# Attention-half RMS statistics in the hybrid trunk: token sum of squares taken by a strided reduce and a ones matmul in place of transposing the outputs

A Trainium2 kernel in raw Bass, reviewed for correctness before it was run.

## The reference

~~~python
import math
import jax, jax.numpy as jnp
from jax import lax
import numpy as np
D_MODEL = 1024
BATCH = 1
SEQ = 1024
DEPTH = 1
CHUNK = 64
D_MIX = D_MODEL
D_A = D_MIX // 2
H_A = 4
C_A = D_A // H_A
MIX_BLOCK = 128
D_B = D_MIX - D_A
HEAD_DIM = 64
H_B = D_B // HEAD_DIM
KV_B = 2
GQA = H_B // KV_B
WINDOW = 128
WIN_CHUNKS = WINDOW // CHUNK
N_BUCKETS = 32
MAX_DISTANCE = 128
IN_WIDTH = 2 * D_A + D_B + 2 * KV_B * HEAD_DIM
D_FF = -(-8 * D_MODEL // (3 * 256)) * 256
EPS = 1e-6
NEG = -1e30
kernel_name = "hybrid_sgu_swa_sink_t5_trunk"
def rms_norm(x, g):
    xf = x.astype(jnp.float32)
    y = xf * lax.rsqrt(jnp.mean(xf * xf, axis=-1, keepdims=True) + EPS)
    return (y * g.astype(jnp.float32)).astype(x.dtype)
def layer_norm(x, g, b):
    xf = x.astype(jnp.float32)
    mu = jnp.mean(xf, axis=-1, keepdims=True)
    var = jnp.mean(jnp.square(xf - mu), axis=-1, keepdims=True)
    y = (xf - mu) * lax.rsqrt(var + EPS)
    return (y * g.astype(jnp.float32) + b.astype(jnp.float32)).astype(x.dtype)
def t5_bucket(rel):
    nb = N_BUCKETS // 2
    bucket = (rel > 0).astype(jnp.int32) * nb
    n = jnp.abs(rel)
    max_exact = nb // 2
    large = max_exact + (jnp.log(jnp.maximum(n, 1).astype(jnp.float32) / max_exact)
                         / math.log(MAX_DISTANCE / max_exact) * (nb - max_exact)).astype(jnp.int32)
    large = jnp.minimum(large, nb - 1)
    return bucket + jnp.where(n < max_exact, n, large)
def spatial_gating(u, v, ln_g, ln_b, w_s, b_s):
    B, S, _ = v.shape
    u = jax.nn.gelu(u)
    v = layer_norm(jax.nn.gelu(v), ln_g, ln_b)
    vb = v.reshape(B, S // MIX_BLOCK, MIX_BLOCK, H_A, C_A)
    chunk_id = jnp.arange(MIX_BLOCK) // CHUNK
    mask = chunk_id[:, None] >= chunk_id[None, :]
    w = jnp.where(mask[None], w_s, jnp.zeros_like(w_s))
    mixed = jnp.einsum('hpq,bnqhc->bnphc', w, vb) + b_s.T[None, None, :, :, None]
    return u * mixed.reshape(B, S, D_A)
def window_sink_attention(q, k, v, sinks, rel_bias):
    B, S = q.shape[:2]
    NC = S // CHUNK
    W = WIN_CHUNKS * CHUNK
    qc = q.reshape(B, NC, CHUNK, KV_B, GQA, HEAD_DIM)
    def band(t):
        tc = t.reshape(B, NC, CHUNK, KV_B, HEAD_DIM)
        tp = jnp.pad(tc, ((0, 0), (WIN_CHUNKS - 1, 0), (0, 0), (0, 0), (0, 0)))
        return jnp.concatenate([tp[:, s:s + NC] for s in range(WIN_CHUNKS)], axis=2)
    kb, vb = band(k), band(v)
    logits = jnp.einsum('bnqkgd,bnjkd->bnkgqj', qc, kb,
                        preferred_element_type=jnp.float32) * (HEAD_DIM ** -0.5)
    qpos = jnp.arange(CHUNK)[:, None]
    jpos = jnp.arange(W)[None, :]
    rel = jpos - (WIN_CHUNKS - 1) * CHUNK - qpos
    bias = rel_bias[t5_bucket(rel)].astype(jnp.float32)
    bias = bias.transpose(2, 0, 1).reshape(KV_B, GQA, CHUNK, W)
    key_abs = jnp.arange(NC)[:, None] * CHUNK + jpos - (WIN_CHUNKS - 1) * CHUNK
    valid = key_abs >= 0
    logits = jnp.where(valid[None, :, None, None, None, :], logits + bias, NEG)
    sink = sinks.astype(jnp.float32).reshape(1, 1, KV_B, GQA, 1, 1)
    m = jnp.maximum(jnp.max(logits, axis=-1, keepdims=True), sink)
    p = jnp.exp(logits - m)
    denom = jnp.sum(p, axis=-1, keepdims=True) + jnp.exp(sink - m)
    out = jnp.einsum('bnkgqj,bnjkd->bnqkgd', (p / denom).astype(v.dtype), vb)
    return out.reshape(B, S, H_B * HEAD_DIM)
def setup_inputs(seed: int = 0) -> dict:
    key = jax.random.key(seed)
    ks = jax.random.split(key, 18)
    f32 = jnp.float32
    nrm = lambda k, shape, s: jax.random.normal(k, shape, f32) * s
    return {
        "x": nrm(ks[0], (BATCH, SEQ, D_MODEL), 1.0),
        "mix_norm_g": 1.0 + nrm(ks[1], (DEPTH, D_MODEL), 0.05),
        "w_in": nrm(ks[2], (DEPTH, D_MODEL, IN_WIDTH), D_MODEL ** -0.5),
        "sgu_ln_g": 1.0 + nrm(ks[3], (DEPTH, D_A), 0.05),
        "sgu_ln_b": nrm(ks[4], (DEPTH, D_A), 0.02),
        "sgu_w": nrm(ks[5], (DEPTH, H_A, MIX_BLOCK, MIX_BLOCK), MIX_BLOCK ** -0.5),
        "sgu_b": 1.0 + nrm(ks[6], (DEPTH, H_A, MIX_BLOCK), 0.1),
        "sinks": nrm(ks[7], (DEPTH, H_B), 0.5),
        "rel_bias": nrm(ks[8], (N_BUCKETS, H_B), 0.5),
        "group_norm_g": 1.0 + nrm(ks[9], (DEPTH, D_MIX), 0.05),
        "w_out": nrm(ks[10], (DEPTH, D_MIX, D_MODEL), D_MIX ** -0.5),
        "ffn_norm_g": 1.0 + nrm(ks[11], (DEPTH, D_MODEL), 0.05),
        "w_gate": nrm(ks[12], (DEPTH, D_MODEL, D_FF), D_MODEL ** -0.5),
        "w_up": nrm(ks[13], (DEPTH, D_MODEL, D_FF), D_MODEL ** -0.5),
        "w_down": nrm(ks[14], (DEPTH, D_FF, D_MODEL), D_FF ** -0.5),
        "final_norm_g": 1.0 + nrm(ks[15], (D_MODEL,), 0.05),
    }
def reference(x, mix_norm_g, w_in, sgu_ln_g, sgu_ln_b, sgu_w, sgu_b, sinks, rel_bias,
              group_norm_g, w_out, ffn_norm_g, w_gate, w_up, w_down, final_norm_g):
    B, S, _ = x.shape
    splits = [D_A, 2 * D_A, 2 * D_A + D_B, 2 * D_A + D_B + KV_B * HEAD_DIM]
    for l in range(DEPTH):
        h = rms_norm(x, mix_norm_g[l])
        proj = h @ w_in[l]
        u_a, v_a, q, k, v = jnp.split(proj, splits, axis=-1)
        y_a = spatial_gating(u_a, v_a, sgu_ln_g[l], sgu_ln_b[l], sgu_w[l], sgu_b[l])
        y_b = window_sink_attention(q.reshape(B, S, H_B, HEAD_DIM),
                                    k.reshape(B, S, KV_B, HEAD_DIM),
                                    v.reshape(B, S, KV_B, HEAD_DIM),
                                    sinks[l], rel_bias)
        y_a = rms_norm(y_a, group_norm_g[l, :D_A])
        y_b = rms_norm(y_b, group_norm_g[l, D_A:])
        x = x + jnp.concatenate([y_a, y_b], axis=-1) @ w_out[l]
        h = rms_norm(x, ffn_norm_g[l])
        x = x + (jax.nn.silu(h @ w_gate[l]) * (h @ w_up[l])) @ w_down[l]
    return rms_norm(x, final_norm_g)
_drawn_inputs = setup_inputs
def setup_inputs(seed=0):
    import zlib
    import numpy as np
    out = dict(_drawn_inputs(seed))
    spreads = {}
    factors = {'sgu_ln_g': 11.454, 'sgu_ln_b': 27.865, 'sinks': 46.696, 'sgu_b': 3.105}
    for name, (base, spread) in spreads.items():
        noise = np.random.default_rng([zlib.crc32(name.encode()), seed]).standard_normal(out[name].shape)
        drawn = base * np.exp(spread * noise) if base else spread * noise
        out[name] = __import__('jax').numpy.asarray(drawn.astype(out[name].dtype))
    for name, factor in factors.items():
        out[name] = (out[name] * factor).astype(out[name].dtype)
    return out
~~~

## The kernel before

This version passed the check below.

Parts that the change does not touch are left out, as marked.

~~~python
import concourse.bass as bass
from concourse import mybir
from contextlib import ExitStack
def bucket_runs(chunk, window, n_buckets, max_distance):
    nb = n_buckets // 2
    exact = nb // 2
    assert max_distance == exact * 2 ** ((nb - exact) // 2)
    def bucket(rel):
        n = abs(rel)
        far = n if n < exact else min(exact + (n * n // (exact * exact)).bit_length() - 1, nb - 1)
        return (nb if rel > 0 else 0) + far
    runs = []
    for at, rel in enumerate(range(1 - window, chunk)):
        if runs and runs[-1][0] == bucket(rel):
            runs[-1][2] = at + 1
        else:
            runs.append([bucket(rel), at, at + 1])
    return runs
def hybrid_trunk_layer(nc, x, xT, mix_gT, w_in, sgu_ln_g, sgu_ln_b, sgu_w, sgu_b, sinks, rel_bias,
                       group_norm_g, w_out, ffn_norm_g, w_gate, w_up, w_down, final_norm_g, out):
    F32, F32R = mybir.dt.float32, mybir.dt.float32r
    ALU, ACT, AX = mybir.AluOpType, mybir.ActivationFunctionType, mybir.AxisListType
    P = 128
    ROWS, D = x.shape
    T = ROWS // P
    K = D // P
    DA = sgu_ln_g.shape[0]
    HA = sgu_w.shape[0]
    NBUCK, HB = rel_bias.shape
    DH = (D - DA) // HB
    KV = 2
    G = HB // KV
    CH = 64
    NCH = ROWS // CH
    WIN = 2 * CH
    KW = CH + P
    FT = w_gate.shape[1] // P
    IT = FT // 2
    HALF = ROWS // 2
    EPS, NEG = 1e-6, -1e30
    SCALE = DH ** -0.5
    C = 512
    HT = T // 2
    assert T == 8 and K == 8 and HA == 4 and G == 4 and D == 2 * C and DA == C
    BASE = -(-(nc.sbuf_usable_end - nc.sbuf_bytes_remaining) // 64) * 64
# ... lines 46 to 73 left out
    NV = K + 2 * HA
    vecs, ones = at("vecs", 206, [NV, P]), at("ones", 206.5, [P, P])
    qT = [at("qT0", 168, [P, NCH // 2, G, CH]), at("qT1", 0, [P, NCH // 2, G, CH])]
    V2 = at("V2", 176, [P, NCH, KV, DH])
    bias = at("bias", 188, [P, KV, 2, WIN])
    S = at("S", 8, [P, KV, 2, 2, WIN])
    pT = at("pT", 12, [P, 2, C])
    yb = [at(f"yb{s}", 16 + 4 * s, [P, 2, G, P], F32R) for s in range(2)]
    yb_raw = at("yb_raw", 24, [P, G, P])
    ya = at("ya", 96, [P, T, 2, HA, P], F32R)
    woA_hi, woA_lo = at("woA_hi", 64, [P, HA, D], F32R), at("woA_lo", 80, [P, HA, D], F32R)
    woB_hi, woB_lo = at("woB_hi", 32, [P, G, D], F32R), at("woB_lo", 48, [P, G, D], F32R)
    woB_raw = [at(f"woB_raw{j}", 144 + 4 * j, [P, D]) for j in range(4)]
    xr = [at(f"xr{s}", a, [P, D]) for s, a in enumerate((160, 164, 26))]
    x2n = at("x2n", 196.25, [P, D])
    ffn_gB = at("ffn_gB", 202, [P, D])
    x2_sq_last = at("x2_sq_last", 16, [P, D])
    QT = HT
    B11 = at("B11", 128, [P, QT, 2, 4, P], F32R)
# ... lines 93 to 96 left out
    COMBO_RAW = {"T1": T14_raw[:, :, 0], "T4": T14_raw[:, :, 1], "T2": T23_raw[:, :, 0], "T3": T23_raw[:, :, 1], "B22": B22_raw[:]}
    COMBO_LO = {"T1": T14_lo[:, :, 0], "T4": T14_lo[:, :, 1], "T2": T23_lo[:, :, 0], "T3": T23_lo[:, :, 1], "B22": B22_lo[:]}
    COMBO_HI = {n: at(n + "_hi", a, [P, QT, 4, P], F32R)[:] for n, a in (("T2", 8), ("T1", 16), ("T3", 32), ("T4", 40), ("B22", 48))}
    COMBO_HI.update(B11=B11[:, :, 0], B21=B21[:, :, 0])
    COMBO_LO.update(B11=B11[:, :, 1], B21=B21[:, :, 1])
    LO_AT = {"P1": (168, 172), "P2": (176, 180), "P3": (184, 186), "P4": (88, 92), "P5": (72, 76), "P6": (64, 68), "P7": (80, 84)}
    HI_AT = {"P1": (170, 174), "P2": (178, 182), "P3": (202, 204), "P4": (90, 94), "P5": (74, 78), "P6": (66, 70), "P7": (82, 86)}
# ... lines 104 to 113 left out
    WQ = C // 2
    wd = at("wd", 162, [P, 4, WQ])
    SLOTS_AT = (128, 136, 144, 152, 64, 72, 80, 112, 120, 88, 96, 104)
    NSLOT = len(SLOTS_AT)
# ... lines 118 to 123 left out
    Y = at("Y", 32, [P, T, D])
    fin_g = at("fin_g", 168, [P, D])
    junk = at("junk", 172, [P, D])
    c0 = [0]
    def cols(n):
        c0[0] += n
        assert c0[0] <= 256
        return small[:, c0[0] - n:c0[0]]
    gains = cols(NV)
    grp_g, ln_g, ln_b = gains[:, 0:K], gains[:, K:K + HA], gains[:, K + HA:NV]
    ssq_x, ms_x, rstd_x = cols(T), cols(T), cols(T)
    st_v, mv_v, ms_v, rstd_v = cols(6), cols(2 * T), cols(T), cols(T)
    ssq_ya, ssqA, msA, rA = cols(HA * T), cols(T), cols(T), cols(T)
    ssqB, msB, rB = cols(T), cols(T), cols(T)
    sinks_rep, neg_sink = cols(HB), cols(HB)
    smax, neg_m, sink_d, den, sink_e, den_all, rden = (cols(HB) for _ in range(7))
    minus_half, mix_g = cols(T), cols(K)
    late = at("late", 207, [P, 64])
    ssq2, ms2, rstd2 = late[:, 0:T], late[:, T:2 * T], late[:, 2 * T:3 * T]
    ssq_f, ms_f, rstd_f = late[:, 3 * T:4 * T], late[:, 4 * T:5 * T], late[:, 5 * T:6 * T]
    ssq_h, ms_h = late[:, 6 * T:6 * T + HT], late[:, 6 * T + HT:7 * T]
    bias_dram = nc.dram_tensor("bias_by_offset", [CH, HB, KW], F32, kind="Internal")
    x2_dram = nc.dram_tensor("x2_rows", [T, P, D], F32, kind="Internal")
    a_dram = {n: nc.dram_tensor(f"act_{n}", [IT, P, C], F32, kind="Internal") for n in ("A11", "A12", "A22", "S1", "S2", "S3", "S4")}
    wT_dram = nc.dram_tensor("w_down_T", [IT, 4, P, C], F32, kind="Internal")
# ... lines 149 to 156 left out
    COL = {"k": 2 * DA + HB * DH, "v": 2 * DA + HB * DH + KV * DH}
    ITEMS = ["k", "v", "u0", "u1", "u2", "u3", "A0", "A1", "A2", "q0", "A3", "q1", "q2", "q3"]
    SLOT = {"k": 0, "v": 1, "u0": 2, "u1": 3, "u2": 0, "u3": 1, "q0": 2, "q1": 3, "q2": 0, "q3": 1}
    UNITS = [(c, h) for c in ("k", "v", "u0", "u1", "u2", "u3") for h in range(2)]
    UNITS += [(f"q{t}", h) for h in range(2) for t in range(G)]
    FREE = {"u2": 2, "u3": 4, "q0": 6, "q1": 8, "q2": 10, "q3": 12}
    NI, NU0, NQ0, NQ1 = len(ITEMS), 4, 12, 16
    NU = len(UNITS)
    PR = ("P1", "P2", "P6", "P5", "P7", "P3", "P4")
    OPENS = ("P1", "P2", "P5")
    ROWS_OF = {"P1": "B11", "P2": "B21", "P3": "B22", "P4": "T4", "P5": "T1", "P6": "T2", "P7": "T3"}
    IDX = {(p, m): 2 * n + m for n, p in enumerate(PR) for m in range(2)}
    NP = 2 * len(PR)
    PREP = [[("P1", 0), ("P1", 1), ("P2", 0), ("P6", 0), ("P2", 1), ("P6", 1)] + [(p, m) for p in ("P5", "P4", "P7", "P3") for m in range(2)]]
    PREP += [[(p, m) for p in ("P1", "P2", "P6", "P4", "P5", "P7", "P3") for m in range(2)]] * (IT - 1)
    SUMS = [[(n, m) for n in order for m in range(2)] for order in [("S1", "S2", "S4", "S3")] + [("S1", "S2", "S3", "S4")] * (IT - 1)]
    WD_AT = [[0]] + [[2 * i - 1, 2 * i] for i in range(1, IT - 1)] + [[2 * IT - 3, 2 * IT - 2, 2 * IT - 1]]
    OUT = [(0, 0), (0, 1)] + [u for r in range(T - 1) for u in ((r + 1, 0), (r + 1, 1), (r, 2), (r, 3))] + [(T - 1, 2), (T - 1, 3)]
# ... lines 175 to 178 left out
    COMBOS = ("T1", "T3", "B22", "T4")
    BANK_A = ((3, 4), (2, 7))
    BANK_B, BANK_C = (5, 6), (0, 1)
    DOWN_BANK = {"P1": (2, 7, 5, 6), "P2": (3, 4, 0, 1)}
    DOWN_BANK.update(P6=DOWN_BANK["P1"], P7=DOWN_BANK["P1"], P4=DOWN_BANK["P1"], P5=DOWN_BANK["P2"], P3=DOWN_BANK["P2"])
    DOWN_A = {"P1": "A11", "P2": "A12", "P3": "S4", "P4": "A22", "P5": "S1", "P6": "S2", "P7": "S3"}
    DOWN_T = {"P5": 1, "P6": 3, "P7": 0, "P4": 2}
    DOWN_W = {"P1": (0, 0), "P2": (1, 0), "P3": (1, 1)}
    DOWN_Y = {"P1": (0, 0), "P2": (0, 0), "P6": (0, 1), "P5": (HT, 1), "P7": (HT, 1), "P3": (0, 1), "P4": (HT, 0)}
    STEPS = [(p, j) for p in PR for j in range(IT)]
    NSTEP = len(STEPS)
    AHEAD = 5
# ... lines 191 to 198 left out
    WARM = 15
    ROOT_BANK, MIX_BANK = (2, 7), (3, 6)
    STORES = [[slice(0, D)]] * (T - 1) + [[slice(0, C), slice(C, D)]]
    with ExitStack() as ctx:
        ps = ctx.enter_context(nc.psum_tensor("ps", [P, 8, C], F32))
        def sem(name):
            return ctx.enter_context(nc.semaphore(name))
# ... lines 206 to 215 left out
        LOADED = [16 if k == 0 else 32 for k in range(K)]
# ... lines 217 to 219 left out
        raw_in = [sem(f"raw_in{s}") for s in range(2)]
        item_hi, item_split, unit_done, unit_out = (sem(n) for n in ("item_hi", "item_split", "unit_done", "unit_out"))
        mix_done, ya_mixed, u_ready, ya_mul, ya_hi_ready, ya_ready, ya_T, ya_squared, ssqA_ready, msA_ready, rA_ready = (
            sem(n) for n in ("mix_done", "ya_mixed", "u_ready", "ya_mul", "ya_hi_ready", "ya_ready", "ya_T", "ya_squared",
                             "ssqA_ready", "msA_ready", "rA_ready"))
        vwin_T, vwin_ready = sem("vwin_T"), sem("vwin_ready")
        logits_done, s_added, s_max, negm_ready, sinkd_ready, p_ready, sinke_ready, den_ready, rden_ready, pn_ready = (
            sem(n) for n in ("logits_done", "s_added", "s_max", "negm_ready", "sinkd_ready", "p_ready", "sinke_ready",
                             "den_ready", "rden_ready", "pn_ready"))
        p_T, pT_ready, pv_done, ybraw_ready, yb_hi_ready, yb_ready, yb_T, yb_squared, msB_ready, rB_ready = (
            sem(n) for n in ("p_T", "pT_ready", "pv_done", "ybraw_ready", "yb_hi_ready", "yb_ready", "yb_T", "yb_squared",
                             "msB_ready", "rB_ready"))
        woB_hi_ready, woB_split = sem("woB_hi_ready"), sem("woB_split")
        xr_in = [sem(f"xr_in{s}") for s in range(3)]
        x2_stored = [sem(f"x2_stored{s}") for s in range(3)]
        out_done, out_added, x2_sq, ms2_ready, rstd2_ready, x2n_ready, h2_T, h2_ready = (
            sem(n) for n in ("out_done", "out_added", "x2_sq", "ms2_ready", "rstd2_ready", "x2n_ready", "h2_T",
                             "h2_ready"))
        A11_in, A12_in, A2_in = ([sem(f"{n}_in{m}") for m in range(2)] for n in ("A11", "A12", "A2"))
        w_hi_ready, w_split, w_summed = sem("w_hi_ready"), sem("w_split"), sem("w_summed")
# ... lines 240 to 253 left out
        def _(sp):
# ... lines 255 to 278 left out
            for k in range(K):
                sp.dma_start(wv_raw[k // 2][:, k % 2, :], w_in_k[:, k, DA:2 * DA]).then_inc(block_in[k] if k else wv0_in, 16)
                xT_load(0, k)
            sp.dma_start(rel_rep[:].rearrange("p b h -> p (b h)"),
                         rel_bias.rearrange("b h -> (b h)").partition_broadcast(CH)).then_inc(rel_in, 16)
            sp.dma_start(vecs[0:HA, :], group_norm_g[0:DA].rearrange("(k p) -> k p", p=P)).then_inc(setup_in, 16)
            sp.dma_start(vecs[HA:K, :].rearrange("t (g d) -> t g d", g=KV),
                         group_norm_g[DA:D].rearrange("(g t d) -> t g d", g=KV, t=G)).then_inc(setup_in, 16)
            sp.dma_start(vecs[K:K + HA, :], sgu_ln_g.rearrange("(k p) -> k p", p=P)).then_inc(setup_in, 16)
            sp.dma_start(vecs[K + HA:NV, :], sgu_ln_b.rearrange("(k p) -> k p", p=P)).then_inc(setup_in, 16)
# ... lines 289 to 481 left out
        def _(pool):
            nc.gpsimd.memset(ident[:], 0.0).then_inc(ident_set, 1)
            nc.gpsimd.memset(minus_half, -0.5).then_inc(consts_ready, 1)
            pool.wait_ge(ident_set, 1)
            nc.gpsimd.affine_select(out=ident[:], in_=ident[:], compare_op=ALU.not_equal, fill=1.0, base=0,
                                    pattern=[[-1, P]], channel_multiplier=1).then_inc(ident_ready, 1)
            def root(src, ms, dst, n, mse, done, value):
                nc.gpsimd.tensor_scalar(ms, src, 1.0 / n, EPS, ALU.mult, ALU.add).then_inc(mse, 1)
                pool.wait_ge(mse, value)
                nc.gpsimd.tensor_tensor(dst, ms, minus_half[:, 0:dst.shape[1]], ALU.pow).then_inc(done, 1)
            def x_roots(h):
                cs = slice(HT * h, HT * h + HT)
                pool.wait_ge(x_sq, HT * h + HT)
                root(ssq_x[:, cs], ms_x[:, cs], rstd_x[:, cs], D, x_mse, x_rstd, h + 1)
            def v_root(r):
                pool.wait_ge(v_stats, r + 1)
                nc.gpsimd.tensor_scalar(ms_v[:, r:r + 1], mv_v[:, 2 * r + 1:2 * r + 2], EPS, None, ALU.add).then_inc(v_mse, 1)
                pool.wait_ge(v_mse, r + 1)
                nc.gpsimd.tensor_tensor(rstd_v[:, r:r + 1], ms_v[:, r:r + 1], minus_half[:, 0:1], ALU.pow).then_inc(v_rstd, 1)
            pool.wait_ge(consts_ready, 1)
            nc.gpsimd.memset(ones[:], 1.0).then_inc(zero_ready, 1)
            nc.gpsimd.memset(kT[:, 0:CH], 0.0).then_inc(zero_ready, 1)
            nc.gpsimd.memset(vT[:, 0:CH], 0.0).then_inc(zero_ready, 1)
            pool.wait_ge(rel_in, 16)
            runs = bucket_runs(CH, WIN, NBUCK, 128)
# ... lines 507 to 519 left out
            def w_sum(i, n, m):
                sub = nc.gpsimd.tensor_tensor
                if n == "S1":
                    pool.wait_ge(A2_in[m], 32 * (i + 1))
                    if i:
                        pool.wait_ge(prod_done, done_at(i - 1, "P5", m))
                    sub(w_r["P5", m][:], A21s[m][:], A22s[m][:], ALU.add).then_inc(w_summed, 1)
                elif n == "S2":
                    if i:
# ... lines 529 to 536 left out
                        pool.wait_ge(prod_done, done_at(i - 1, "P7", m))
                    sub(w_r["P7", m][:], (w_r["P1", m] if i else A11x[m])[:], A21s[m][:], ALU.subtract).then_inc(w_summed, 1)
                else:
                    pool.wait_ge(A12_in[m], 16 * (i + 2))
                    if i:
                        pool.wait_ge(prod_done, done_at(i - 1, "P3", m))
                    pool.wait_ge(w_summed, summed_at(i, "S2", m))
                    sub(w_r["P3", m][:], w_r["P2", m][:], w_r["P6", m][:], ALU.subtract).then_inc(w_summed, 1)
            for r in range(T):
                pool.wait_ge(yb_squared, r + 1)
                root(ssqB[:, r:r + 1], msB[:, r:r + 1], rB[:, r:r + 1], DA, msB_ready, rB_ready, r + 1)
                if r == T - 1:
                    pool.wait_ge(out_done, out_at(T - 1, 1))
                    for n, m in SUMS[0][:2]:
                        w_sum(0, n, m)
                if r >= 1:
                    pool.wait_ge(x2_sq, r)
                    root(ssq2[:, r - 1:r], ms2[:, r - 1:r], rstd2[:, r - 1:r], D, ms2_ready, rstd2_ready, r)
            for n, m in SUMS[0][2:5]:
                w_sum(0, n, m)
            def wd_sums(q):
                n = 4 * q
                pool.wait_ge(wd_in, 32 * (q + 1))
                for d, x, y in ((1, 1, 0), (3, 3, 1), (2, 2, 3), (0, 3, 0)):
                    nc.gpsimd.tensor_tensor(wd[:, d, :], wd[:, x, :], wd[:, y, :], ALU.subtract).then_inc(wd_summed, 1)
                    n += 1
                    pool.wait_ge(wd_summed, n)
            def a_sums(i):
                pool.wait_ge(a_ready, 4 * i + 3)
                if i:
                    pool.wait_ge(A12_S_out, 80 * i)
                nc.gpsimd.tensor_tensor(Q1[:], U2[:], U5[:], ALU.add).then_inc(a_summed, 1)
                if i:
                    pool.wait_ge(A12_S_out, 80 * i)
                pool.wait_ge(a_summed, 4 * i + 1)
                nc.gpsimd.tensor_tensor(Q2[:], Q1[:], U1[i % 2][:], ALU.subtract).then_inc(a_summed, 1)
                nc.gpsimd.tensor_tensor(U2[:], U1[i % 2][:], U2[:], ALU.subtract).then_inc(a_summed, 1)
                if i:
                    pool.wait_ge(A12_S_out, 80 * i)
                pool.wait_ge(a_ready, 4 * i + 4)
                pool.wait_ge(a_summed, 4 * i + 2)
                nc.gpsimd.tensor_tensor(Q4[:], U4[:], Q2[:], ALU.subtract).then_inc(a_summed, 1)
            pool.wait_ge(x2_sq, T)
            root(ssq2[:, T - 1:T], ms2[:, T - 1:T], rstd2[:, T - 1:T], D, ms2_ready, rstd2_ready, T)
# ... lines 581 to 599 left out
            pool.wait_ge(half_sq, HT)
            nc.gpsimd.tensor_scalar(ms_h, ssq_h, 1.0 / D, EPS, ALU.mult, ALU.add).then_inc(half_mse, 1)
            pool.wait_ge(half_mse, 1)
            for r in range(HT, T):
                pool.wait_ge(ssq_ready, r + 1)
                nc.gpsimd.tensor_scalar(ms_f[:, r:r + 1], ssq_f[:, r:r + 1], 1.0 / D, ms_h[:, r - HT:r - HT + 1], ALU.mult, ALU.add).then_inc(fin_mse, 1)
                pool.wait_ge(fin_mse, r + 1)
                nc.gpsimd.tensor_tensor(rstd_f[:, r:r + 1], ms_f[:, r:r + 1], minus_half[:, 0:1], ALU.pow).then_inc(fin_rstd, 1)
        @block.tensor
        def _(pe):
# ... lines 610 to 643 left out
            for k in range(1, K):
                gate_block(0, k)
                if k == 5:
# ... lines 647 to 649 left out
                    last.then_inc(setup_T, 1)
                    nc.tensor.transpose(ps[:, 4, 0:NV], vecs[:], ident[0:NV, 0:NV]).then_inc(setup_T, 1)
            pe.wait_ge(gains_ready, 1)
            pe.wait_ge(wT_copied, 1)
            for k in range(K):
                gate_block(1, k)
                if k == 4:
                    pe.wait_ge(wT_ready, 1)
                    pe.wait_ge(zero_ready, 3)
                    pe.wait_ge(v_ready, HT)
                    mm(ps[:, 3, :], ones[:], sgu_wT[:].rearrange("q h p -> q (h p)"), start=True, stop=True).then_inc(rowsum_done, 1)
                    roots_T(0)
            def unit(j):
# ... lines 663 to 733 left out
            def probs_T(r, ci):
                pe.wait_ge(pn_ready, r + 1)
                if ci == 1:
                    pe.wait_ge(pT_ready, 2 * r + 1)
                for g in range(KV):
                    for tp in range(2):
                        last = nc.tensor.transpose(ps[:, 5, (2 * g + tp) * P:(2 * g + tp + 1) * P], S[:, g, ci, tp, :], ident[:])
                last.then_inc(p_T, 1)
            def values(r):
                pe.wait_ge(pT_ready, 2 * r + 2)
                if r:
                    pe.wait_ge(yb_squared, r)
                for ci in range(2):
                    for g in range(KV):
                        last = mm(ps[g * DH:(g + 1) * DH, 6, ci * G * CH:(ci + 1) * G * CH], V2[:, 2 * r + ci, g, :], pT[:, ci, g * G * CH:(g + 1) * G * CH],
                                  start=True, stop=True)
                last.then_inc(pv_done, 1)
            def yb_rows(r):
                pe.wait_ge(ybraw_ready, r + 1)
                for t in range(G):
                    last = nc.tensor.transpose(ps[:, 6, t * P:(t + 1) * P], yb_raw[:, t, :], ident[:])
                last.then_inc(yb_T, 1)
            unit(NQ1)
            logits(0)
            unit(NQ1 + 1)
            unit(NQ1 + 2)
            probs_T(0, 0)
            unit(NQ1 + 3)
            probs_T(0, 1)
            logits(1)
            values(0)
            def out_unit(r, n):
                u = out_at(r, n) - 1
                h = n % 2
# ... lines 768 to 774 left out
                else:
                    pe.wait_ge(yb_ready, r + 1)
                    lhs = [yb[r % 2][:, hl] for hl in range(2)]
                    rhs = (woB_hi, woB_lo)
# ... lines 779 to 791 left out
                elif r == T - 1:
                    pe.wait_ge(out_added, out_at(T - 1, 2 + kh))
                elif r or kh:
                    pe.wait_ge(h2_ready, 2 * r + kh)
                for k in range(4):
                    a = (4 * kh + k) * P
                    last = nc.tensor.transpose(ps[:, H2_BANK[r, kh], k * P:(k + 1) * P], x2n[:, a:a + P], ident[:])
                last.then_inc(h2_T, 1)
            out_unit(0, 0)
            yb_rows(0)
            out_unit(0, 1)
            out_unit(1, 0)
            probs_T(1, 0)
            logits(2)
            probs_T(1, 1)
            for r in range(T):
                if 0 < r < T - 1:
                    yb_rows(r)
                    probs_T(r + 1, 0)
                    out_unit(r + 1, 0)
                    probs_T(r + 1, 1)
                if 0 < r < T - 2:
                    logits(r + 2)
                if r + 1 < T:
                    if 0 < r < T - 2:
                        h2_transposed(r - 1, 0)
                    out_unit(r + 1, 1)
                    if r == T - 2:
                        h2_transposed(r - 1, 0)
                    values(r + 1)
                    if 0 < r < T - 2:
                        h2_transposed(r - 1, 1)
                out_unit(r, 2)
                if r == T - 2:
                    h2_transposed(r - 1, 1)
                if r == T - 2:
                    yb_rows(r + 1)
                out_unit(r, 3)
            def product(i, p, m):
                pe.wait_ge(w_split, split_at(i, p, m))
                if i == 0:
                    if p in ("P1", "P2"):
                        pe.wait_ge(h2_ready, 2 * HT)
                    else:
                        pe.wait_ge(combo_ready, HT + ("P6", "P5", "P7", "P3", "P4").index(p))
                if p == "P1":
                    if i >= 2 and m == 0:
# ... lines 839 to 842 left out
                        pe.wait_ge(s_added, 2 * T + 1)
                    if i == 1:
                        pe.wait_ge(h2_ready, 2 * T)
                elif p == "P2":
                    if i:
                        pe.wait_ge(c_summed, 6 * (i - 1) + 1 + m)
                    elif m == 0:
                        pe.wait_ge(pT_ready, 2 * T)
                    else:
                        pe.wait_ge(yb_squared, T)
                elif p == "P6":
                    pe.wait_ge(copied, 6 * i + 1 + m)
                elif p == "P5":
                    if i:
                        pe.wait_ge(c_summed, 6 * (i - 1) + 5 + m)
                    else:
                        pe.wait_ge(h2_ready, 2 * T)
                elif p == "P7":
                    pe.wait_ge(copied, 6 * i + 3 + m)
# ... lines 862 to 907 left out
        def _(act_e):
            actv = nc.scalar.activation
            def square(r):
                act_e.wait_ge(x_in[r % 4], 16 * (r // 4 + 1))
                actv(xs[r % 4][:], xs[r % 4][:], ACT.Square, accum_out=ssq_x[:, r:r + 1]).then_inc(x_sq, 1)
            def xT_block(h, k):
                act_e.wait_ge(block_in[k], LOADED[k] + 16 * h)
# ... lines 915 to 927 left out
            ARRIVED = [0, 0]
# ... lines 929 to 994 left out
            NEXT = {0: ["A0"], 1: ["A1"], 2: ["A2"], 3: ["q0"], 4: ["A3"], 5: ["q1"], 7: ["q2"]}
# ... lines 996 to 1016 left out
                yield
            def probs_to_sbuf(r, ci):
                act_e.wait_ge(p_T, 2 * r + ci + 1)
                if r:
                    act_e.wait_ge(pv_done, r)
                actv(pT[:, ci, :], ps[:, 5, :], ACT.Copy).then_inc(pT_ready, 1)
            def yb_to_sbuf(r):
                act_e.wait_ge(pv_done, r + 1)
                if r:
                    act_e.wait_ge(yb_T, r)
                    act_e.wait_ge(yb_ready, r)
                actv(yb_raw[:].rearrange("p t (c q) -> p t c q", c=2), ps[:, 6, :].rearrange("p (c t q) -> p t c q", c=2, t=G),
                     ACT.Copy).then_inc(ybraw_ready, 1)
                act_e.wait_ge(ybraw_ready, r + 1)
                if r >= 2:
                    act_e.wait_ge(out_done, out_at(r - 2, 3))
                actv(yb[r % 2][:, 0], yb_raw[:], ACT.Copy).then_inc(yb_hi_ready, 1)
            def yb_square(r):
                act_e.wait_ge(yb_T, r + 1)
                actv(ps[:, 6, :], ps[:, 6, :], ACT.Square, accum_out=ssqB[:, r:r + 1]).then_inc(yb_squared, 1)
            def woB_piece(t):
                act_e.wait_ge(block_in[t], LOADED[t] + 48)
                if t == 0:
                    act_e.wait_ge(unit_done, NU)
                actv(woB_hi[:, t, :], woB_raw[t][:], ACT.Copy, scale=grp_g[:, HA + t:HA + t + 1]).then_inc(woB_hi_ready, 1)
            def x2_square(r):
                act_e.wait_ge(out_added, out_at(r, 3))
                if r and r < T - 1:
                    act_e.wait_ge(h2_T, 2 * r)
                actv((x2n if r < T - 1 else x2_sq_last)[:], xr[r % 3][:], ACT.Square, accum_out=ssq2[:, r:r + 1]).then_inc(x2_sq, 1)
            def h2_split(r, kh):
                flat = "p k n -> p (k n)"
# ... lines 1049 to 1056 left out
            def T2_hi(t):
                act_e.wait_ge(T2_raw, t + 1)
                if t == 0:
                    act_e.wait_ge(pv_done, T)
                    act_e.wait_ge(p_T, 2 * T)
                actv(COMBO_HI["T2"][:, t].rearrange("p k n -> p (k n)"), T23_raw[:, t, 0].rearrange("p k n -> p (k n)"), ACT.Copy).then_inc(combo_hi, 1)
            def combo_to_hi(n):
# ... lines 1064 to 1127 left out
            def copy_product(i, n):
# ... lines 1129 to 1133 left out
                    dst = G1
                    if i:
                        act_e.wait_ge(a_ready, 4 * i - 3)
                elif n == 1:
                    dst = U1[i % 2]
                    if i >= 2:
                        act_e.wait_ge(A11_out[i % 2], 16 * (i // 2))
                        act_e.wait_ge(a_summed, 4 * (i - 2) + 3)
                    if i == 1:
                        act_e.wait_ge(yb_T, T)
                elif n == 2:
                    dst = G2
                    if i:
                        act_e.wait_ge(a_ready, 4 * i - 1)
                elif n == 3:
                    dst = U2
                    if i:
                        act_e.wait_ge(A12_S_out, 80 * i)
                elif n == 4:
# ... lines 1153 to 1235 left out
            def row_square(r):
                if r < HT:
                    act_e.wait_ge(y_added, HT * (len(PR) - 2) + r + 1)
                    act_e.wait_ge(half_sq, HT)
                    if r:
                        act_e.wait_ge(ssq_ready, r)
                    actv(junk[:], Y[:, r, :], ACT.Square, accum_out=ssq_f[:, r:r + 1]).then_inc(ssq_ready, 1)
                else:
                    act_e.wait_ge(y_added, HT * (len(PR) - 1) + r - HT + 1)
                    act_e.wait_ge(ssq_ready, r)
                    actv(junk[:, 0:C], Y[:, r, 0:C], ACT.Square, accum_out=ssq_f[:, r:r + 1]).then_inc(ssq_ready, 1)
            for s in range(4, NSTEP):
                step_to_hi(s)
            for r in range(HT, T):
# ... lines 1250 to 1253 left out
                else:
                    act_e.wait_ge(half_sq, r - HT)
                actv(junk[:, C:D], Y[:, r, C:D], ACT.Square, accum_out=ssq_h[:, r - HT:r - HT + 1]).then_inc(half_sq, 1)
            for r in range(T):
                row_square(r)
        @block.vector
        def _(dve):
# ... lines 1261 to 1348 left out
            def ya_mix(m):
# ... lines 1350 to 1356 left out
                stt(ya_raw[m % 2][:].rearrange("p (t n) -> p t n", n=P), ps[:, MIX_BANK[m % 2], :].rearrange("p (t n) -> p t n", n=P), ln_g[:, h:h + 1],
                    Bc[:, h, :].unsqueeze(1).to_broadcast([P, HT, P]), ALU.mult, ALU.add).then_inc(ya_mixed, 1)
            def ya_gate(m):
                dve.wait_ge(ya_mixed, m + 1)
                dve.wait_ge(u_ready, m + 1)
                tt(ya_raw[m % 2][:], ya_raw[m % 2][:], ps[:, (NU0 + m) % 2, :], ALU.mult).then_inc(ya_mul, 1)
            def ya_lo_rows(m):
                h, half = m // 2, m % 2
# ... lines 1365 to 1370 left out
            NEXT = {0: ["A0"], 1: ["A1"], 2: ["A2"], 3: ["q0"], 4: ["A3"], 5: ["q1"], 7: ["q2"]}
# ... lines 1372 to 1388 left out
            dve.wait_ge(ya_squared, 2 * HA)
            nc.vector.tensor_reduce(ssqA, ssq_ya.rearrange("p (h t) -> p t h", h=HA), AX.X, ALU.add).then_inc(ssqA_ready, 1)
            value_copy(1)
            evict(NQ0 + 2)
# ... lines 1393 to 1396 left out
            def add_bias(r):
# ... lines 1398 to 1400 left out
                else:
                    dve.wait_ge(p_T, 2 * r)
                dve.wait_ge(logits_done, r + 1)
                for g in range(KV):
# ... lines 1405 to 1413 left out
            def maxima(r):
                nc.vector.tensor_reduce(smax, S[:].rearrange("p g c a j -> p (g c a) j"), AX.X, ALU.max).then_inc(s_max, 1)
                dve.wait_ge(s_max, r + 1)
                stt(neg_m, smax, -1.0, neg_sink, ALU.mult, ALU.min).then_inc(negm_ready, 1)
                dve.wait_ge(negm_ready, r + 1)
                tt(sink_d, neg_m, neg_sink, ALU.subtract).then_inc(sinkd_ready, 1)
            def normal_probs(r):
                dve.wait_ge(p_ready, r + 1)
                dve.wait_ge(sinke_ready, r + 1)
                tt(den_all, den, sink_e, ALU.add).then_inc(den_ready, 1)
                dve.wait_ge(den_ready, r + 1)
                nc.vector.reciprocal(rden, den_all).then_inc(rden_ready, 1)
                dve.wait_ge(rden_ready, r + 1)
                flat = S[:].rearrange("p g c a j -> p (g c a) j")
                tt(flat, flat, rden.unsqueeze(2).to_broadcast([P, HB, WIN]), ALU.mult).then_inc(pn_ready, 1)
            def yb_lo(r):
                dve.wait_ge(yb_hi_ready, r + 1)
                tt(yb[r % 2][:, 1], yb_raw[:], yb[r % 2][:, 0].bitcast(F32), ALU.subtract).then_inc(yb_ready, 1)
            def woB_piece(t):
                dve.wait_ge(woB_hi_ready, t + 1)
                stt(woB_lo[:, t, :], woB_raw[t][:], grp_g[:, HA + t:HA + t + 1], woB_hi[:, t, :].bitcast(F32), ALU.mult, ALU.subtract).then_inc(woB_split, 1)
            def add_out(r, n):
                u, h = out_at(r, n) - 1, n % 2
                cs = slice(h * C, (h + 1) * C)
                dve.wait_ge(out_done, u + 1)
                if n == 0:
                    dve.wait_ge(xr_in[r % 3], 16 * (r // 3 + 1))
                    if r == 0:
                        dve.wait_ge(rA_ready, 1)
                if n == 2:
                    dve.wait_ge(rB_ready, r + 1)
                    dve.wait_ge(out_added, out_at(r, 1))
                scale = (rA if n < 2 else rB)[:, r:r + 1]
                stt(xr[r % 3][:, cs], ps[:, u % 3, :], scale, xr[r % 3][:, cs], ALU.mult, ALU.add).then_inc(out_added, 1)
            def norm_x2(r):
                if r == 0:
# ... lines 1450 to 1453 left out
                if r == T - 1:
                    stt(x2n[:, 0:C], xr[r % 3][:, 0:C], rstd2[:, r:r + 1], ffn_gB[:, 0:C], ALU.mult, ALU.mult).then_inc(x2n_half, 1)
                    stt(x2n[:, C:D], xr[r % 3][:, C:D], rstd2[:, r:r + 1], ffn_gB[:, C:D], ALU.mult, ALU.mult).then_inc(x2n_ready, 1)
                    return
                stt(x2n[:], xr[r % 3][:], rstd2[:, r:r + 1], ffn_gB[:], ALU.mult, ALU.mult).then_inc(x2n_ready, 1)
            def h2_lo(r, kh):
                flat = "p k n -> p (k n)"
# ... lines 1461 to 1505 left out
            evict(NQ1 + 1)
            normal_probs(0)
            evict(NQ1 + 2)
            evict(NQ1 + 3)
            add_bias(1)
            maxima(1)
            yb_lo(0)
            add_out(0, 0)
            normal_probs(1)
            add_out(0, 1)
            add_out(1, 0)
            woB_piece(0)
            woB_piece(1)
            for r in range(T):
                if r:
                    norm_x2(r - 1)
                if r and r + 1 < T:
                    add_out(r + 1, 0)
                if r + 2 < T:
                    add_bias(r + 2)
                    maxima(r + 2)
                if r == 0:
                    woB_piece(2)
                    woB_piece(3)
                if r + 1 < T:
                    if r:
                        h2_lo(r - 1, 0)
                    add_out(r + 1, 1)
                    yb_lo(r + 1)
                add_out(r, 2)
                if r + 2 < T:
                    normal_probs(r + 2)
                if r and r + 1 < T:
                    h2_lo(r - 1, 1)
                add_out(r, 3)
                if r == T - 2:
                    T2_to_lo(0)
                    T2_to_lo(1)
                if r == T - 3:
                    weight_lo(0, "P1", 0)
                    weight_lo(0, "P1", 1)
            weight_lo(0, "P2", 0)
            weight_lo(0, "P6", 0)
            norm_x2(T - 1)
            h2_lo(T - 2, 0)
            h2_lo(T - 2, 1)
            weight_lo(0, "P2", 1)
            def sum_product(i, n):
# ... lines 1554 to 1557 left out
                dve.wait_ge(copied, 6 * i + (1, 5, 3)[g] + m)
                tt(dst[:], ps[:, bank(i, p, m), :], dst[:], ALU.add).then_inc(c_summed, 1)
            def gate(i, n):
                dve.wait_ge(silu_done, 4 * i + n + 1)
                if n < 3:
                    u = (U1[i % 2], U5, U2)[n]
                    dve.wait_ge(c_summed, 6 * i + 2 * n + 2)
                    tt(u[:], (G1, G5, G2)[n][:], u[:], ALU.mult).then_inc(a_ready, 1)
                else:
                    dve.wait_ge(prod_done, done_at(i, "P4", 1))
# ... lines 1568 to 1570 left out
                    else:
                        dve.wait_ge(w_summed, summed_at(0, "S3", 1))
                    tt(U4[:], ps[:, bank(i, "P4", 1), :], G5[:], ALU.mult).then_inc(a_ready, 1)
            def step_to_lo(s):
                n = s % NSLOT
# ... lines 1576 to 1674 left out
_INS = ["x", "xT", "mix_gT", "w_in", "sgu_ln_g", "sgu_ln_b", "sgu_w", "sgu_b", "sinks", "rel_bias",
        "group_norm_g", "w_out", "ffn_norm_g", "w_gate", "w_up", "w_down", "final_norm_g"]
def kernel(**inputs):
# ... lines 1678 to 1685 left out
    for name in _INS:
# ... lines 1687 to 1690 left out
        args.append(nc.dram_tensor(f"in_{name}", a.shape, _mybir.dt.from_np(a.dtype), kind="ExternalInput").ap())
    shape = arrays["in_x"].shape
    out = nc.dram_tensor("out_0", shape, _mybir.dt.float32, kind="ExternalOutput").ap()
# ... lines 1694 to 1697 left out
~~~

## The change

The attention half needs one mean square per token for its group norm. Before, TensorE transposed `yb_raw` back to token rows in bank 6 and ScalarE squared the rows with an accumulator output. Now ScalarE squares the feature-major values where they lie in bank 6, VectorE adds the four heads of each KV group into `yb_sq`, and a one-column matmul against `ones` adds over the partitions. VectorE then forms the mean plus EPS and GpSimd only takes the power, so four transposes per row group leave the PE and one step leaves GpSimd.

~~~diff
--- before.py
+++ after.py
@@ -79,8 +79,9 @@
     S = at("S", 8, [P, KV, 2, 2, WIN])
     pT = at("pT", 12, [P, 2, C])
     yb = [at(f"yb{s}", 16 + 4 * s, [P, 2, G, P], F32R) for s in range(2)]
     yb_raw = at("yb_raw", 24, [P, G, P])
+    yb_sq = at("yb_sq", 206, [P, P])
     ya = at("ya", 96, [P, T, 2, HA, P], F32R)
     woA_hi, woA_lo = at("woA_hi", 64, [P, HA, D], F32R), at("woA_lo", 80, [P, HA, D], F32R)
     woB_hi, woB_lo = at("woB_hi", 32, [P, G, D], F32R), at("woB_lo", 48, [P, G, D], F32R)
     woB_raw = [at(f"woB_raw{j}", 144 + 4 * j, [P, D]) for j in range(4)]
@@ -133,9 +134,9 @@
     grp_g, ln_g, ln_b = gains[:, 0:K], gains[:, K:K + HA], gains[:, K + HA:NV]
     ssq_x, ms_x, rstd_x = cols(T), cols(T), cols(T)
     st_v, mv_v, ms_v, rstd_v = cols(6), cols(2 * T), cols(T), cols(T)
     ssq_ya, ssqA, msA, rA = cols(HA * T), cols(T), cols(T), cols(T)
-    ssqB, msB, rB = cols(T), cols(T), cols(T)
+    msB, rB = cols(T), cols(T)
     sinks_rep, neg_sink = cols(HB), cols(HB)
     smax, neg_m, sink_d, den, sink_e, den_all, rden = (cols(HB) for _ in range(7))
     minus_half, mix_g = cols(T), cols(K)
     late = at("late", 207, [P, 64])
@@ -225,10 +226,10 @@
         vwin_T, vwin_ready = sem("vwin_T"), sem("vwin_ready")
         logits_done, s_added, s_max, negm_ready, sinkd_ready, p_ready, sinke_ready, den_ready, rden_ready, pn_ready = (
             sem(n) for n in ("logits_done", "s_added", "s_max", "negm_ready", "sinkd_ready", "p_ready", "sinke_ready",
                              "den_ready", "rden_ready", "pn_ready"))
-        p_T, pT_ready, pv_done, ybraw_ready, yb_hi_ready, yb_ready, yb_T, yb_squared, msB_ready, rB_ready = (
-            sem(n) for n in ("p_T", "pT_ready", "pv_done", "ybraw_ready", "yb_hi_ready", "yb_ready", "yb_T", "yb_squared",
+        p_T, pT_ready, pv_done, ybraw_ready, yb_hi_ready, yb_ready, yb_squared, yb_summed, yb_total, msB_ready, rB_ready = (
+            sem(n) for n in ("p_T", "pT_ready", "pv_done", "ybraw_ready", "yb_hi_ready", "yb_ready", "yb_squared", "yb_summed", "yb_total",
                              "msB_ready", "rB_ready"))
         woB_hi_ready, woB_split = sem("woB_hi_ready"), sem("woB_split")
         xr_in = [sem(f"xr_in{s}") for s in range(3)]
         x2_stored = [sem(f"x2_stored{s}") for s in range(3)]
@@ -542,10 +543,10 @@
                         pool.wait_ge(prod_done, done_at(i - 1, "P3", m))
                     pool.wait_ge(w_summed, summed_at(i, "S2", m))
                     sub(w_r["P3", m][:], w_r["P2", m][:], w_r["P6", m][:], ALU.subtract).then_inc(w_summed, 1)
             for r in range(T):
-                pool.wait_ge(yb_squared, r + 1)
-                root(ssqB[:, r:r + 1], msB[:, r:r + 1], rB[:, r:r + 1], DA, msB_ready, rB_ready, r + 1)
+                pool.wait_ge(msB_ready, r + 1)
+                nc.gpsimd.tensor_tensor(rB[:, r:r + 1], msB[:, r:r + 1], minus_half[:, 0:1], ALU.pow).then_inc(rB_ready, 1)
                 if r == T - 1:
                     pool.wait_ge(out_done, out_at(T - 1, 1))
                     for n, m in SUMS[0][:2]:
                         w_sum(0, n, m)
@@ -741,19 +742,17 @@
                 last.then_inc(p_T, 1)
             def values(r):
                 pe.wait_ge(pT_ready, 2 * r + 2)
                 if r:
-                    pe.wait_ge(yb_squared, r)
+                    pe.wait_ge(msB_ready, r)
                 for ci in range(2):
                     for g in range(KV):
                         last = mm(ps[g * DH:(g + 1) * DH, 6, ci * G * CH:(ci + 1) * G * CH], V2[:, 2 * r + ci, g, :], pT[:, ci, g * G * CH:(g + 1) * G * CH],
                                   start=True, stop=True)
                 last.then_inc(pv_done, 1)
-            def yb_rows(r):
-                pe.wait_ge(ybraw_ready, r + 1)
-                for t in range(G):
-                    last = nc.tensor.transpose(ps[:, 6, t * P:(t + 1) * P], yb_raw[:, t, :], ident[:])
-                last.then_inc(yb_T, 1)
+            def yb_totals(r):
+                pe.wait_ge(yb_summed, r + 1)
+                mm(ps[:, 6, 0:1], yb_sq[:], ones[:, 0:1], start=True, stop=True).then_inc(yb_total, 1)
             unit(NQ1)
             logits(0)
             unit(NQ1 + 1)
             unit(NQ1 + 2)
@@ -797,20 +796,20 @@
                     a = (4 * kh + k) * P
                     last = nc.tensor.transpose(ps[:, H2_BANK[r, kh], k * P:(k + 1) * P], x2n[:, a:a + P], ident[:])
                 last.then_inc(h2_T, 1)
             out_unit(0, 0)
-            yb_rows(0)
             out_unit(0, 1)
             out_unit(1, 0)
             probs_T(1, 0)
+            yb_totals(0)
             logits(2)
             probs_T(1, 1)
             for r in range(T):
                 if 0 < r < T - 1:
-                    yb_rows(r)
                     probs_T(r + 1, 0)
                     out_unit(r + 1, 0)
                     probs_T(r + 1, 1)
+                    yb_totals(r)
                 if 0 < r < T - 2:
                     logits(r + 2)
                 if r + 1 < T:
                     if 0 < r < T - 2:
@@ -823,11 +822,11 @@
                         h2_transposed(r - 1, 1)
                 out_unit(r, 2)
                 if r == T - 2:
                     h2_transposed(r - 1, 1)
+                out_unit(r, 3)
                 if r == T - 2:
-                    yb_rows(r + 1)
-                out_unit(r, 3)
+                    yb_totals(r + 1)
             def product(i, p, m):
                 pe.wait_ge(w_split, split_at(i, p, m))
                 if i == 0:
                     if p in ("P1", "P2"):
@@ -848,9 +847,9 @@
                         pe.wait_ge(c_summed, 6 * (i - 1) + 1 + m)
                     elif m == 0:
                         pe.wait_ge(pT_ready, 2 * T)
                     else:
-                        pe.wait_ge(yb_squared, T)
+                        pe.wait_ge(msB_ready, T)
                 elif p == "P6":
                     pe.wait_ge(copied, 6 * i + 1 + m)
                 elif p == "P5":
                     if i:
@@ -1022,19 +1021,17 @@
                 actv(pT[:, ci, :], ps[:, 5, :], ACT.Copy).then_inc(pT_ready, 1)
             def yb_to_sbuf(r):
                 act_e.wait_ge(pv_done, r + 1)
                 if r:
-                    act_e.wait_ge(yb_T, r)
                     act_e.wait_ge(yb_ready, r)
                 actv(yb_raw[:].rearrange("p t (c q) -> p t c q", c=2), ps[:, 6, :].rearrange("p (c t q) -> p t c q", c=2, t=G),
                      ACT.Copy).then_inc(ybraw_ready, 1)
                 act_e.wait_ge(ybraw_ready, r + 1)
                 if r >= 2:
                     act_e.wait_ge(out_done, out_at(r - 2, 3))
                 actv(yb[r % 2][:, 0], yb_raw[:], ACT.Copy).then_inc(yb_hi_ready, 1)
             def yb_square(r):
-                act_e.wait_ge(yb_T, r + 1)
-                actv(ps[:, 6, :], ps[:, 6, :], ACT.Square, accum_out=ssqB[:, r:r + 1]).then_inc(yb_squared, 1)
+                actv(ps[:, 6, :], ps[:, 6, :], ACT.Square).then_inc(yb_squared, 1)
             def woB_piece(t):
                 act_e.wait_ge(block_in[t], LOADED[t] + 48)
                 if t == 0:
                     act_e.wait_ge(unit_done, NU)
@@ -1139,9 +1136,9 @@
                     if i >= 2:
                         act_e.wait_ge(A11_out[i % 2], 16 * (i // 2))
                         act_e.wait_ge(a_summed, 4 * (i - 2) + 3)
                     if i == 1:
-                        act_e.wait_ge(yb_T, T)
+                        act_e.wait_ge(yb_ready, T)
                 elif n == 2:
                     dst = G2
                     if i:
                         act_e.wait_ge(a_ready, 4 * i - 1)
@@ -1428,8 +1425,17 @@
                 tt(flat, flat, rden.unsqueeze(2).to_broadcast([P, HB, WIN]), ALU.mult).then_inc(pn_ready, 1)
             def yb_lo(r):
                 dve.wait_ge(yb_hi_ready, r + 1)
                 tt(yb[r % 2][:, 1], yb_raw[:], yb[r % 2][:, 0].bitcast(F32), ALU.subtract).then_inc(yb_ready, 1)
+            def yb_sum(r):
+                dve.wait_ge(yb_squared, r + 1)
+                if r:
+                    dve.wait_ge(yb_total, r)
+                tensor = ps[:, 6, :].rearrange("p (c t q) -> p c q t", c=2, t=G)
+                nc.vector.tensor_reduce(yb_sq[:].rearrange("p (c q) -> p c q", c=2), tensor, AX.X, ALU.add).then_inc(yb_summed, 1)
+            def yb_mean(r):
+                dve.wait_ge(yb_total, r + 1)
+                ts(msB[:, r:r + 1], ps[:, 6, 0:1], 1.0 / DA, EPS, ALU.mult, ALU.add).then_inc(msB_ready, 1)
             def woB_piece(t):
                 dve.wait_ge(woB_hi_ready, t + 1)
                 stt(woB_lo[:, t, :], woB_raw[t][:], grp_g[:, HA + t:HA + t + 1], woB_hi[:, t, :].bitcast(F32), ALU.mult, ALU.subtract).then_inc(woB_split, 1)
             def add_out(r, n):
@@ -1511,8 +1517,9 @@
             maxima(1)
             yb_lo(0)
             add_out(0, 0)
             normal_probs(1)
+            yb_sum(0)
             add_out(0, 1)
             add_out(1, 0)
             woB_piece(0)
             woB_piece(1)
@@ -1529,16 +1536,22 @@
                     woB_piece(3)
                 if r + 1 < T:
                     if r:
                         h2_lo(r - 1, 0)
+                    if r + 2 < T or r == 0:
+                        yb_mean(r)
                     add_out(r + 1, 1)
                     yb_lo(r + 1)
+                if r + 2 >= T and r:
+                    yb_mean(r)
                 add_out(r, 2)
                 if r + 2 < T:
                     normal_probs(r + 2)
                 if r and r + 1 < T:
                     h2_lo(r - 1, 1)
                 add_out(r, 3)
+                if r + 1 < T:
+                    yb_sum(r + 1)
                 if r == T - 2:
                     T2_to_lo(0)
                     T2_to_lo(1)
                 if r == T - 3:
~~~

## The check

The check is the build for the chip, then a run in the instruction-level simulator with its race detector on. The run must end, and the outputs must be finite and agree with the reference within bounds. The ways it can end:

A. it passes
B. a data race: two accesses to the same memory (SBUF, PSUM or DRAM) that nothing orders, a PSUM bank conflict among them
C. a semaphore race: a wait that different increments can meet, or an increment or clear that is not ordered with a wait and can change what the wait sees
D. deadlock or hang: instructions wait on each other for ever, whether the build finds the cycle, the simulator stops, or the run times out
E. NaN or inf turns up in an output or on the way
F. wrong values: finite, but they differ from the reference by more than the check allows
G. a read of memory that was never written or still holds another tile's data, or an access out of bounds
H. the build refuses the kernel: no space, an operand or instruction that the hardware rules do not allow, or a check of the builder such as low-precision accumulation
I. the chip stops the program with an error

## The review, before the run

**Engine order and waits (least trust): the VectorE loop near the end, `r == T - 2`.**
- Bank 6 is now released by `msB_ready`. `values(r)` has `pe.wait_ge(msB_ready, r)`, so `values(7)` needs 7 increments.
- The only remaining producer is `yb_mean`, one increment per call. `values(7)` therefore needs `yb_mean(0)` to `yb_mean(6)`.
- VectorE at r = 0 takes the inner call (`r == 0`), before `yb_lo(1)`.
- VectorE at r = 1..5 takes the inner call (`r + 2 < T`), before `yb_lo(r + 1)`. Both orders are right.
- At r = 6, `6 + 2 < 8` is false, so the inner call is skipped. The order is `h2_lo(5, 0)`, `add_out(7, 1)`, `yb_lo(7)`, and only then `if r + 2 >= T and r: yb_mean(r)`.
- `yb_lo(7)` waits for `yb_hi_ready` 8. Only `yb_to_sbuf(7)` on ScalarE gives that, and it first waits for `pv_done` 8.
- `pv_done` 8 comes from `values(7)`, which waits for `msB_ready` 7. That is `yb_mean(6)`, queued behind `yb_lo(7)` on the in-order VectorE.

The cycle is closed: VectorE `yb_lo(7)` → ScalarE `yb_to_sbuf(7)` → PE `values(7)` → VectorE `yb_mean(6)`. `msB_ready` stays at 6, `pv_done` and `yb_hi_ready` at 7. GpSimd also stops at `msB_ready` 7. The old release, `yb_squared`, came from ScalarE and did not depend on VectorE passing `yb_lo(7)` in this loop.

**Earlier trips.** `yb_totals(0)` needs `yb_sum(0)`, which follows `normal_probs(1)`; that needs `logits(1)`, already issued. For r = 1..6, `yb_totals(r)` needs the `yb_sum(r)` at the end of VectorE trip r - 1, whose `out_unit(r - 1, 3)` the PE has already issued. No earlier cycle is visible. Where ScalarE calls `yb_square` is hidden, but its old wait on `yb_T` forces it after `yb_to_sbuf(r)`, and the old wait of `values(r + 1)` on `yb_squared` forces it before `yb_to_sbuf(r + 1)`.

**Bank 6.**
- The accesses run matmul, ScalarE copy, ScalarE square, VectorE reduce, PE one-column matmul, VectorE read.
- They are chained by `pv_done`, `ybraw_ready`, `yb_squared`, `yb_summed`, `yb_total`.
- The next `values` and P2 (m = 1) wait for `msB_ready`. No race or collision found.

**`yb_sq`.** It lies at 206 KiB over `vecs`, 512 bytes, ending where `ones` starts at 206.5. `vecs` is last read by the setup transpose, long before. Reuse is ordered by `dve.wait_ge(yb_total, r)`. `ones` was ordered for the PE by `zero_ready` 3, and no visible buffer covers it.

**`yb_raw`.** The PE no longer reads it, so dropping the `yb_T` waits is sound. `yb_ready` covers VectorE's last read, also before the `U1` write at i = 1.

**Values.**
- The bank's columns are (c t q), matching the existing copy to `yb_raw`. The view `p c q t` reduced over X leaves (c q), the 128 tokens.
- `yb_sq` as the stationary operand against `ones[:, 0:1]` gives one sum per token partition, the layout `rB` needs.
- Mean, EPS and power are unchanged.

**Build.** `ts` is assumed to be defined with `tt` and `stt` in the hidden lines. The semaphore count rises by one. No hidden use of `yb_T` or `ssqB` is suspected.

Chances: A 2%, B 2%, C 1%, D 91%, E 0.5%, F 1%, G 0.5%, H 2%, I 0%.
Forecast: D.

## The result

The version deadlocked.

~~~text
DeadlockException: Deadlock detected!
simulate(): machine quiescent with 60 timeline(s) still parked — deadlock:
  core 0 I-1195: parked on SemWait { wait: SyncWait { sync_type: semaphore, id: 185, ant_name: Some("msB_ready"), wait_mode: sem_ge_imm, wait_value: Some(2), wait_reg: None }, receive_overhead_ns: 35 }
  core 0 I-1197: parked on DeviceAcquire { device: Engine { engine: Pool, component: WAIT_STAGE }, role: OTHER, parts: DeviceParts { mask: 65535, mode: 0 } }
  core 0 I-1199: parked on DeviceAcquire { device: Engine { engine: Pool, component: WAIT_STAGE }, role: OTHER, parts: DeviceParts { mask: 65535, mode: 0 } }
  core 0 I-1201: parked on DeviceAcquire { device: Engine { engine: Pool, component: WAIT_STAGE }, role: OTHER, parts: DeviceParts { mask: 65535, mode: 0 } }
  core 0 I-1203: parked on DeviceAcquire { device: Engine { engine: Pool, component: WAIT_STAGE }, role: OTHER, parts: DeviceParts { mask: 65535, mode: 0 } }
  core 0 I-1205: parked on DeviceAcquire { device: Engine { engine: Pool, component: WAIT_STAGE }, role: OTHER, parts: DeviceParts { mask: 65535, mode: 0 } }
  core 0 I-1207: parked on DeviceAcquire { device: Engine { engine: Pool, component: WAIT_STAGE }, role: OTHER, parts: DeviceParts { mask: 65535, mode: 0 } }
  core 0 I-1209: parked on DeviceAcquire { device: Engine { engine: Pool, component: WAIT_STAGE }, role: OTHER, parts: DeviceParts { mask: 65535, mode: 0 } }
  core 0 I-1211: parked on DeviceAcquire { device: Engine { engine: Pool, component: WAIT_STAGE }, role: OTHER, parts: DeviceParts { mask: 65535, mode: 0 } }
  core 0 I-1219: parked on DeviceAcquire { device: Engine { engine: Pool, component: ISSUE_QUEUE }, role: OTHER, parts: DeviceParts { mask: 65535, mode: 0 } }
  core 0 I-2947: parked on DeviceAcquire { device: Engine { engine: PE, component: WAIT_STAGE }, role: OTHER, parts: DeviceParts { mask: 65535, mode: 0 } }
  core 0 I-2947: parked on SemWait { wait: SyncWait { sync_type: semaphore, id: 200, ant_name: Some("x2n_ready"), wait_mode: sem_ge_imm, wait_value: Some(1), wait_reg: None }, receive_overhead_ns: 29 }
  core 0 I-2948: parked on DeviceAcquire { device: Engine { engine: PE, component: WAIT_STAGE }, role: OTHER, parts: DeviceParts { mask: 65535, mode: 0 } }
  core 0 I-2949: parked on DeviceAcquire { device: Engine { engine: PE, component: WAIT_STAGE }, role: OTHER, parts: DeviceParts { mask: 65535, mode: 0 } }
  core 0 I-2950: parked on DeviceAcquire { device: Engine { engine: PE, component: WAIT_STAGE }, role: OTHER, parts: D
~~~

## The repair

A later version passed the same check. Against the failing version:

~~~diff
--- before.py
+++ after.py
@@ -538,27 +538,27 @@
                         pool.wait_ge(prod_done, done_at(i - 1, "P7", m))
                     sub(w_r["P7", m][:], (w_r["P1", m] if i else A11x[m])[:], A21s[m][:], ALU.subtract).then_inc(w_summed, 1)
                 else:
                     pool.wait_ge(A12_in[m], 16 * (i + 2))
                     if i:
                         pool.wait_ge(prod_done, done_at(i - 1, "P3", m))
                     pool.wait_ge(w_summed, summed_at(i, "S2", m))
                     sub(w_r["P3", m][:], w_r["P2", m][:], w_r["P6", m][:], ALU.subtract).then_inc(w_summed, 1)
             for r in range(T):
-                pool.wait_ge(msB_ready, r + 1)
-                nc.gpsimd.tensor_tensor(rB[:, r:r + 1], msB[:, r:r + 1], minus_half[:, 0:1], ALU.pow).then_inc(rB_ready, 1)
                 if r == T - 1:
                     pool.wait_ge(out_done, out_at(T - 1, 1))
                     for n, m in SUMS[0][:2]:
                         w_sum(0, n, m)
                 if r >= 1:
                     pool.wait_ge(x2_sq, r)
                     root(ssq2[:, r - 1:r], ms2[:, r - 1:r], rstd2[:, r - 1:r], D, ms2_ready, rstd2_ready, r)
+                pool.wait_ge(msB_ready, r + 1)
+                nc.gpsimd.tensor_tensor(rB[:, r:r + 1], msB[:, r:r + 1], minus_half[:, 0:1], ALU.pow).then_inc(rB_ready, 1)
             for n, m in SUMS[0][2:5]:
                 w_sum(0, n, m)
             def wd_sums(q):
                 n = 4 * q
                 pool.wait_ge(wd_in, 32 * (q + 1))
                 for d, x, y in ((1, 1, 0), (3, 3, 1), (2, 2, 3), (0, 3, 0)):
                     nc.gpsimd.tensor_tensor(wd[:, d, :], wd[:, x, :], wd[:, y, :], ALU.subtract).then_inc(wd_summed, 1)
                     n += 1
                     pool.wait_ge(wd_summed, n)
@@ -1531,23 +1531,22 @@
                 if r + 2 < T:
                     add_bias(r + 2)
                     maxima(r + 2)
                 if r == 0:
                     woB_piece(2)
                     woB_piece(3)
                 if r + 1 < T:
                     if r:
                         h2_lo(r - 1, 0)
-                    if r + 2 < T or r == 0:
-                        yb_mean(r)
+                    yb_mean(r)
                     add_out(r + 1, 1)
                     yb_lo(r + 1)
-                if r + 2 >= T and r:
+                else:
                     yb_mean(r)
                 add_out(r, 2)
                 if r + 2 < T:
                     normal_probs(r + 2)
                 if r and r + 1 < T:
                     h2_lo(r - 1, 1)
                 add_out(r, 3)
                 if r + 1 < T:
                     yb_sum(r + 1)
~~~

## Which parts matter

Each of these was run through the same check:

- only the part of the repair at lines 547 to 548 (from `pool.wait_ge(msB_ready, r + 1)`) of the failing version: deadlocked, as before
- only the part of the repair at lines 556 to 556 (from `for n, m in SUMS[0][2:5]:`) of the failing version: failed with a data race ("RaceCondition: Single-core race (core 0) / WRITE(small_91) without proper synchronization with prior op WRITE(small_91) which is Pool instruction #63, but this WRITE is only synchronized with Pool instructions through #62. / Prior Instruction I-1193 :  PL TensorTensor wait:S[msB_ready]>=1 out=[dt.float32@small_91_set+142:[[256, 128], [1, 1]]] in=[dt.float32@small_91_set+134:[[256, 128], [1, 1]], dt.float32@small_91_set+222:[[256, 128], [1, 1]]] op=AluOpType.pow  update:S[rB_ready]++1")
- only the part of the repair at lines 1540 to 1544 (from `if r + 2 < T or r == 0:`) of the failing version: deadlocked, as before
- the repair without its part at lines 547 to 548 (from `pool.wait_ge(msB_ready, r + 1)`) of the failing version: failed with a data race ("RaceCondition: Single-core race (core 0) / WRITE(small_91) without proper synchronization with prior op WRITE(small_91) which is Pool instruction #63, but this WRITE is only synchronized with Pool instructions through #62. / Prior Instruction I-1193 :  PL TensorTensor wait:S[msB_ready]>=1 out=[dt.float32@small_91_set+142:[[256, 128], [1, 1]]] in=[dt.float32@small_91_set+134:[[256, 128], [1, 1]], dt.float32@small_91_set+222:[[256, 128], [1, 1]]] op=AluOpType.pow  update:S[rB_ready]++1")
- the repair without its part at lines 556 to 556 (from `for n, m in SUMS[0][2:5]:`) of the failing version: deadlocked, as before
- the repair without its part at lines 1540 to 1544 (from `if r + 2 < T or r == 0:`) of the failing version: deadlocked, as before

## Why

**The fault.** Two lock cycles were built. In both, an in-order engine waits for `msB_ready` ahead of work that VectorE needs before it can give `msB_ready`. The run stopped in the earlier one, at trip r = 1.

**The first cycle, in code order.**
- On GpSimd, trip r begins with `pool.wait_ge(msB_ready, r + 1)` and the power for `rB`. Behind them stands `root(ssq2[:, r - 1:r], ..., rstd2_ready, r)`.
- On VectorE, trip r begins with `norm_x2(r - 1)`, which reads `rstd2`. Behind it stands `yb_mean(r)`, now the only producer of `msB_ready`.
- At r = 1 GpSimd waits for `msB_ready` 2, which `yb_mean(1)` would give. `yb_mean(1)` is queued behind `norm_x2(0)`.
- `norm_x2(0)` needs the `rstd2` that `root` makes under `rstd2_ready` 1. That `root` is queued behind the GpSimd wait.

At r = 0 nothing closes, because neither engine has the `rstd2` step there.

**The message.** `msB_ready` with `wait_value: Some(2)` fits r + 1 at r = 1, and the lines after it show further work held for the Pool engine. PE is parked on `x2n_ready` 1. The first `h2_transposed` call is `h2_transposed(0, 0)` in PE trip 1, and `norm_x2(0)` gives that increment. PE is therefore a victim: `yb_totals(1)` stands before that call.

The old code waited there for `yb_squared`. ScalarE gave that after `yb_rows(r)` on PE, which stood before `h2_transposed(r - 1, 0)`, so it did not wait for `norm_x2(r - 1)`.

**The second cycle.** At r = 6 the test `r + 2 < T or r == 0` is false, so VectorE runs `yb_lo(7)` before `yb_mean(6)`. `yb_lo(7)` needs `yb_to_sbuf(7)`, which needs `values(7)`, which waits for `msB_ready` 7 from `yb_mean(6)`. The failing run never got that far.

**The repair.**
- Moving the wait and the power below the `x2_sq` block (lines 547 to 548 out, line 556 in) lets GpSimd issue `rstd2` for r - 1 before it waits for `msB_ready`. This removes the first cycle.
- Calling `yb_mean(r)` before `yb_lo(r + 1)` for every r < T - 1 changes only r = 6. This removes the second cycle.

Both are real cures, since each breaks a circular order. No hunk of the repair is idle.

**What the part runs decide.** The VectorE part alone still deadlocked, so the GpSimd order matters by itself. The repair without the VectorE part deadlocked, so the second cycle is real too.

The other part runs split a single move in two. With only the insertion, GpSimd computes each `rB` twice, and the detector objects to two unordered writes of `small_91`. With only the removal, nothing increments `rB_ready`, and `add_out(0, 2)` waits for it in vain. Those outcomes come from the split and are no further faults.

**Not settled.** The lines in which `norm_x2` waits are left out, and the message is cut before any VectorE entry. The `rstd2_ready` wait is inferred from the operand `rstd2[:, r:r + 1]` and from the cure. The part runs marked "deadlocked, as before" print no parked list, so the trip at which each stopped comes from counting.

## On a chip

It would hang on a chip as well: the engines have separate streams, VectorE and GpSimd run theirs in order, and the waits can never be met, which the Trainium skill's page "Debugging Trainium Hangs" gives as a kernel-level cause of hangs. The execute would end in `NRT_TIMEOUT` or status 1204; no chip run is shown.

## The review in hindsight

The letter was right and the cycle the review named exists: the repair without its VectorE part still deadlocked. What decided it was listing the producers of `msB_ready` and placing `yb_mean(6)` behind `yb_lo(7)`.

It is not the cycle the run met. The review said "`msB_ready` stays at 6" and "No earlier cycle is visible", but the run stopped with GpSimd waiting for 2.

The slip is in two steps. For r = 0 and r = 1..5 it wrote "Both orders are right". That holds for `yb_mean(r)` against `yb_lo(r + 1)`, and the repair keeps those orders, but the review did not go on to `norm_x2(r - 1)`, which stands ahead of `yb_mean(r)` from r = 1 on. For GpSimd it noted only that it "also stops at `msB_ready` 7". GpSimd is indeed a victim in the cycle the review named, but the review did not ask what stood behind GpSimd's wait in the earlier trips.

The printed GpSimd loop shows `root(ssq2..., rstd2_ready, r)` shortly after the changed lines, past a block that runs at `r == T - 1`, and `norm_x2` shows `rstd2[:, r:r + 1]` as an operand. The wait inside `norm_x2` is left out, but those two lines were enough to raise the suspicion. The review's remark that the old release did not depend on VectorE passing `yb_lo(7)` in the loop, applied in the same way to the GpSimd wait and `norm_x2(r - 1)`, would have pointed to it.

## What to carry to other kernels

When a change moves a semaphore's producer to another engine, visit every wait on that semaphore, on every engine, and list what is queued behind it. Then list what stands before the new producer in its own stream; if the second list needs anything in the first, directly or through a third engine, the engines lock. Do this for each trip, with the edge conditions worked out, and go on after one cycle is found: here there were two, and the run stopped in the earlier one.
